# A change to a kernel

A Trainium2 kernel in raw Bass. Each change is traced through the code before it is run; then its result is given, and at the end why.

## The inputs

From the reference program:

~~~python
D_MODEL = 1024
BATCH = 1
SEQ = 256
DEPTH = 2
HEAD_DIM = 64
N_HEADS_SB = 8
N_HEADS_RET = 8
N_HEADS_SWA = 16
N_KV_SWA = 4
WINDOW = 128
Q_BLOCK = 128
RET_CHUNK = 128
ROPE_THETA = 10000.0
N_GROUPS = 4
EXPERTS_PER_GROUP = 8
N_EXPERTS = N_GROUPS * EXPERTS_PER_GROUP
TOP_K_IN_GROUP = 2
D_EXPERT = 512
MOE_BLOCK = 256
EPS = 1e-6
W_SB = N_HEADS_SB * HEAD_DIM
W_RET = N_HEADS_RET * HEAD_DIM
IN_AB = 3 * W_SB + 4 * W_RET
OUT_AB = W_SB + W_RET
W_Q_SWA = N_HEADS_SWA * HEAD_DIM
W_KV_SWA = N_KV_SWA * HEAD_DIM
IN_C = W_Q_SWA + 2 * W_KV_SWA
N_EVEN = (DEPTH + 1) // 2
N_ODD = DEPTH // 2
kernel_name = 'hybrid_sb_retnet_swa_hmoe'
_drawn_inputs = setup_inputs
def setup_inputs(seed: int = 0) -> dict:
    key = jax.random.key(seed)
    ks = jax.random.split(key, 20)
    f32 = jnp.float32
    nrm = lambda k, shape, fan_in: jax.random.normal(k, shape, f32) * (fan_in ** -0.5)
    return {
        'x': jax.random.normal(ks[0], (BATCH, SEQ, D_MODEL), f32),
        'attn_norm_g': 1.0 + 0.02 * jax.random.normal(ks[1], (DEPTH, D_MODEL), f32),
        'ffn_norm_g': 1.0 + 0.02 * jax.random.normal(ks[2], (DEPTH, D_MODEL), f32),
        'w_in_ab': nrm(ks[3], (N_EVEN, D_MODEL, IN_AB), D_MODEL),
        'w_out_ab': nrm(ks[4], (N_EVEN, OUT_AB, D_MODEL), OUT_AB),
        'ret_gn_g': 1.0 + 0.02 * jax.random.normal(ks[5], (N_EVEN, W_RET), f32),
        'w_in_c': nrm(ks[6], (N_ODD, D_MODEL, IN_C), D_MODEL),
        'b_in_c': 0.02 * jax.random.normal(ks[7], (N_ODD, IN_C), f32),
        'sinks': 0.5 * jax.random.normal(ks[8], (N_ODD, N_HEADS_SWA), f32),
        'w_out_c': nrm(ks[9], (N_ODD, W_Q_SWA, D_MODEL), W_Q_SWA),
        'b_out_c': 0.02 * jax.random.normal(ks[10], (N_ODD, D_MODEL), f32),
        'w_group': nrm(ks[11], (DEPTH, D_MODEL, N_GROUPS), D_MODEL),
        'w_expert_router': nrm(ks[12], (DEPTH, D_MODEL, N_EXPERTS), D_MODEL),
        'w_gate': nrm(ks[13], (DEPTH, N_EXPERTS, D_MODEL, D_EXPERT), D_MODEL),
        'w_up': nrm(ks[14], (DEPTH, N_EXPERTS, D_MODEL, D_EXPERT), D_MODEL),
        'w_down': nrm(ks[15], (DEPTH, N_EXPERTS, D_EXPERT, D_MODEL), D_EXPERT),
        'final_norm_g': 1.0 + 0.02 * jax.random.normal(ks[16], (D_MODEL,), f32),
    }
def setup_inputs(seed=0):
    import zlib
    import numpy as np
    out = dict(_drawn_inputs(seed))
    spreads = {}
    factors = {'sinks': 4.896, 'final_norm_g': 2.864}
    for name, (base, spread) in spreads.items():
        noise = np.random.default_rng([zlib.crc32(name.encode()), seed]).standard_normal(out[name].shape)
        drawn = base * np.exp(spread * noise) if base else spread * noise
        out[name] = __import__('jax').numpy.asarray(drawn.astype(out[name].dtype))
    for name, factor in factors.items():
        out[name] = (out[name] * factor).astype(out[name].dtype)
    return out
~~~

## The kernel

This version passes the check below. Parts that the changes do not touch are left out, as marked.

~~~python
from contextlib import ExitStack
import numpy as np
import concourse.bass as bass
from concourse import mybir
F32 = mybir.dt.float32
I32 = mybir.dt.int32
ALU = mybir.AluOpType
ACT = mybir.ActivationFunctionType
AX_X = mybir.AxisListType.X
P = 128
D = 1024
S = 256
NB = S // P
KD = D // P
HD = 64
HALF = 512
DEPTH = 2
SB_HEADS = 8
SB_GROUPS = SB_HEADS // 2
RET_HEADS = 8
TRI = 384
AB_IN = 7
AB_UNITS = AB_IN + 2
SWA_HEADS = 16
KV_HEADS = 4
C_IN = 3
C_UNITS = C_IN + 2
C_COLS = [2 * HALF, 0, HALF]
C_CHUNKS = [0, 2, 4, 6, 1, 3, 5, 7]
C_LOW, C_HIGH = AB_UNITS + 1, AB_UNITS + 2
EXPERTS = 32
GROUPS = 4
PER_GROUP = EXPERTS // GROUPS
DE = 512
MH = DE // P
CAP = 32
QUAD = P // CAP
PASSES = S // CAP
QUADS = EXPERTS // QUAD
QUAD_UNITS = 3 * QUAD
ROUTER = GROUPS + EXPERTS
RING = 7
LOOP = 8
PARKED = 3
# ... lines 45 to 50 stand in the diff
PER_QUAD = 5
LOGIT_PITCH = 64
DESK = 2112
STORE = RING * UNIT + SPARE * UNIT + DESK
ARENA = STORE - RING * UNIT
EPS = 1e-6
BIG = 1e30
FAR = 1024
LEAST = float(np.finfo(np.float32).tiny)
NORMS = 2 * DEPTH + 1
EARLY = {"ident": 128, "before": 128, "neg_from": 128, "cos": NB * HD, "sin": NB * HD}
LATE = {"router": DEPTH * KD * ROUTER, "gn_gain": 4, "swa_mask": TRI, "slots": 2 * CAP, "ahead_of": PER_GROUP * PER_GROUP,
        "out_bias": KD}
def by_chunk(rows):
    return rows.reshape(-1, P, KD).transpose(1, 0, 2).reshape(P, -1)
def chunk_columns(w):
    return np.ascontiguousarray(w.reshape(D, P, KD).transpose(0, 2, 1).reshape(D, D))
def out_units_by_halves(w):
    return np.ascontiguousarray(w.reshape(2, 4, P, 2, HALF).transpose(0, 2, 3, 1, 4).reshape(2, P, UNIT))
def down_by_chunk(w):
    return np.ascontiguousarray(w.reshape(DEPTH, EXPERTS, DE, P, KD).swapaxes(3, 4).reshape(DEPTH, EXPERTS, DE, D))
def experts_aside(w):
    return np.ascontiguousarray(w.reshape(DEPTH, QUADS, QUAD, P, UNIT).swapaxes(2, 3))
def chunks_aside(w):
    return np.ascontiguousarray(w.reshape(DEPTH, QUADS, QUAD, P, KD, DE).transpose(0, 1, 3, 4, 2, 5))
def column_units(w, cols):
    return np.ascontiguousarray(np.stack([w[:, c:c + HALF].reshape(P, KD, HALF) for c in cols]))
def rotary_columns(w):
    cols = np.arange(AB_IN * HALF)
    order = [[j + i for i in (0, 2, 1, 3)] for j in range(0, RET_HEADS, 4)]
    for u in (3, 4):
        unit = [u * HALF + h * HD + half * (HD // 2) + np.arange(HD // 2) for four in order for half in range(2) for h in four]
        cols[u * HALF:(u + 1) * HALF] = np.concatenate(unit)
    return np.ascontiguousarray(w[:, cols])
def rope_by_feature():
    f32 = np.float32
    inv = f32(10000.0) ** (-np.arange(0, HD, 2, dtype=f32) / f32(HD))
    ang = np.arange(S, dtype=f32)[None, :] * np.tile(inv, P // (HD // 2))[:, None]
    return np.concatenate([np.cos(ang), np.sin(ang)], 1).astype(f32)
def tables(attn_norm_g, ffn_norm_g, final_norm_g, ret_gn_g, w_group, w_expert_router, b_out_c):
    f32 = np.float32
    p, c = np.arange(P)[:, None], np.arange(P)[None, :]
    before = (p < c).astype(f32)
    inv = f32(10000.0) ** (-np.arange(0, HD, 2, dtype=f32) / f32(HD))
    ang = np.arange(S, dtype=f32)[:, None] * inv[None, :]
    cos, sin = np.cos(ang), np.sin(ang)
    cos2 = np.concatenate([cos, cos], 1).reshape(NB, P, HD).transpose(1, 0, 2).reshape(P, -1)
    sin2 = np.concatenate([-sin, sin], 1).reshape(NB, P, HD).transpose(1, 0, 2).reshape(P, -1)
    gains = by_chunk(np.concatenate([np.stack([attn_norm_g, ffn_norm_g], 1).reshape(2 * DEPTH, D), final_norm_g[None]]))
    early = np.concatenate([np.eye(P, dtype=f32), before, before - 1, cos2, sin2], 1)
    log_g = np.log(f32(1.0) - f32(2.0) ** (f32(-5.0) - np.arange(RET_HEADS, dtype=f32)))
    ahead = np.arange(S, dtype=f32)[None, None, :] - np.arange(P, dtype=f32)[:, None, None]
    decay = np.where(ahead >= 0, np.exp(log_g[None, :, None] * np.maximum(ahead, 0)), 0) * HD ** -0.5
    decay = np.concatenate([decay, decay[:, :, 0:P]], 2)
    diag = np.where(c <= p, 0, BIG)
    swa = np.concatenate([diag, np.where(c > p, 0, BIG), diag], 1)
    one, other = np.arange(PER_GROUP)[:, None], np.arange(PER_GROUP)[None, :]
    ahead_of = np.where(other < one, -LEAST, np.where(other > one, 0, BIG))
    row = np.concatenate([np.arange(1, CAP + 1), np.arange(FAR, FAR + CAP), ahead_of.reshape(-1)])
    router = np.concatenate([w_group, w_expert_router], 2).reshape(DEPTH, P, KD, ROUTER)
    router = router.transpose(1, 0, 2, 3).reshape(P, -1)
    gn_gain = ret_gn_g[0].reshape(4, P).T
    late = np.concatenate([router, gn_gain, swa, np.tile(row, (P, 1)), by_chunk(b_out_c)], 1)
    return gains.astype(f32), early.astype(f32), late.astype(f32), decay.reshape(P, -1).astype(f32)
def hybrid_trunk(nc, b_in_c, sinks, w_gate, w_up, w_down, xT, w_ab, w_c, wo_ab, wo_c, gain_table, early_table,
                 late_table, decay_table, rope_table, out):
    ctx = ExitStack()
    with ctx:
# ... lines 119 to 121 left out
        def sem(name):
            return ctx.enter_context(nc.semaphore(name))
# ... lines 124 to 142 left out
        rounds = sb("rounds", [1, DEPTH, 4], I32)
        store = sb("store", [P, STORE])
        ring = store[:, 0:RING * UNIT].rearrange("p (s n) -> p s n", s=RING)
        arena = store[:, RING * UNIT:STORE]
# ... lines 147 to 149 left out
        def carve(*shape, at=None):
            n = int(np.prod(shape))
            lo = pos[0] if at is None else at
            if at is None:
                pos[0] += n
            assert lo + n <= ARENA
            v = arena[:, lo:lo + n]
# ... lines 157 to 161 left out
        def spare(i):
            return 0 if i == SPARE - 1 else UNIT + DESK + i * UNIT
        DESK_END = UNIT + DESK
        pos[0] = UNIT
# ... lines 166 to 170 left out
        assert pos[0] <= spare(0) + UNIT
# ... lines 172 to 174 left out
        assert pos[0] <= spare(1) + UNIT
        pos[0] = spare(2)
        sb_qT, sb_kT, r_v, r_w = carve(SB_GROUPS, S), carve(SB_GROUPS, S), carve(NB, HALF), carve(2, TRI)
        assert pos[0] <= spare(2) + UNIT
# ... lines 179 to 181 left out
        assert pos[0] <= spare(3) + UNIT
# ... lines 183 to 187 left out
                   5: flat(r_gate).rearrange("p (k n) -> p k n", k=4), 6: flat(rope_a).rearrange("p (k n) -> p k n", k=4)}
        r_oT = r_sq.rearrange("p b c -> p (b c)").rearrange("p (c n) -> p c n", c=4)
        pos[0] = UNIT
        c_v, c_pT = carve(NB, KV_HEADS * HD), carve(2, TRI)
        c_min, c_sum, c_den = (carve(SWA_HEADS, NB) for _ in range(3))
        assert pos[0] <= DESK_END
        pos[0] = spare(0)
        c_in, c_a, c_b, c_k = (carve(NB, HALF) for _ in range(4))
        assert pos[0] <= spare(0) + UNIT
        pos[0] = spare(1)
        c_bin, c_kT = carve(C_IN * HALF), carve(KV_HEADS, S)
        c_x_all, c_x_rest, c_x_high = (carve(4, P) for _ in range(3))
        assert pos[0] <= spare(1) + UNIT
        pos[0] = spare(2)
        c_s, c_p = carve(2, TRI), carve(4, TRI)
        c_qT = [carve(4, S), hr[:].rearrange("p b k c -> p (b k c)")[:, 0:4 * S].rearrange("p (k n) -> p k n", k=4)]
        c_x_apart = carve(4, P)
        assert pos[0] <= spare(2) + UNIT
        x_sums[1] = (c_x_all, c_x_rest, c_x_high, c_x_apart)
        for u in (C_LOW, C_HIGH):
            w_mixed[u] = hr[:].rearrange("p b k c -> p (b k c)")[:, 4 * S:8 * S].rearrange("p (k n) -> p k n", k=4)
        pos[0] = spare(3)
        c_q, attT = carve(NB, D), carve(KD, S)
        pos[0] = UNIT
        pick, pick_w = carve(NB, P), carve(NB, P)
        e_h, e_hT = carve(DE), carve(MH, P)
        pick_wT = carve(S)
        assert pos[0] <= DESK_END
        e_y = hg[:].rearrange("p k n -> p (k n)")[:, 0:D].rearrange("p (k c) -> p k c", k=KD)
        xeT = hg[:].rearrange("p k n -> p (k n)")[:, D:D + KD * P].rearrange("p (k n) -> p k n", k=KD)
        early_rows = [flat(hT[:])[:, 0:D], flat(hT[:])[:, D:2 * D]]
        last_y = xeT.rearrange("p (e j) n -> p e j n", e=QUAD)
        last_wT = e_y.rearrange("p (e j) n -> p e (j n)", e=QUAD)
        squared = hr[:].rearrange("p b k c -> p (b k c)").rearrange("p (k n) -> p k n", k=KD)
        outT = squared
        spent = [0]
        def small(*shape):
            n = int(np.prod(shape))
            v = tmp[:, spent[0]:spent[0] + n]
            spent[0] += n
            if len(shape) == 2:
                v = v.rearrange("p (a b) -> p a b", a=shape[0])
            if len(shape) == 3:
                v = v.rearrange("p (a b c) -> p a b c", a=shape[0], b=shape[1])
            return v
        g_max, g_sum, e_first, e_second, e_ratio, e_den, gate1, gate2 = (small(NB) for _ in range(8))
        g_log, g_less, g_exp, g_rank, g_room, g_hot = (small(NB, GROUPS) for _ in range(6))
        e_own, chosen = (small(NB, GROUPS, PER_GROUP) for _ in range(2))
        g_ahead = small(NB * GROUPS, GROUPS)
        own, own_rank, hot1, hot2, own1, own2 = (small(NB, PER_GROUP) for _ in range(6))
        own_ahead = small(NB * PER_GROUP, PER_GROUP)
        slot_rstd = small(1)
        fullest, fullest_all, fullest_of = small(1), small(1), small(NB)
        more = small(PASSES - 1)
        gn_sum, gn_rstd = small(NB, RET_HEADS), small(NB, RET_HEADS)
        spot = {}
        for table, parts in ((early, EARLY), (late, LATE)):
            lo = 0
            for name, n in parts.items():
                spot[name] = table[:, lo:lo + n]
                lo += n
        ident, before, neg_from = spot["ident"], spot["before"], spot["neg_from"]
        cos = spot["cos"].rearrange("p (b c) -> p b c", b=NB)
        sin = spot["sin"].rearrange("p (b c) -> p b c", b=NB)
        router = spot["router"].rearrange("p (l k n) -> p l k n", l=DEPTH, k=KD)
        gn_gain, swa_mask, out_bias = spot["gn_gain"], spot["swa_mask"], spot["out_bias"]
        slots, far_slots = spot["slots"][:, 0:CAP], spot["slots"][:, CAP:2 * CAP]
# ... lines 255 to 261 stand in the diff
        ones_set = sem("ones_set")
        dve_step, act_step, pool_step = sem("dve_step"), sem("act_step"), sem("pool_step")
        h_done = sem("h_done")
        h_put = sem("h_put")
        scaled = sem("scaled")
        squares = sem("squares")
        summed = sem("summed")
        dve_chunks = sem("dve_chunks")
        ms_done = sem("ms_done")
        ms_out = sem("ms_out")
        rooted = sem("rooted")
        spread_done = sem("spread_done")
        over_rms_done = sem("over_rms_done")
        router_scaled = sem("router_scaled")
        hr_turned = sem("hr_turned")
        hr_done = sem("hr_done")
        out_ready = sem("out_ready")
        out_done = sem("out_done")
        sevens = {n: sem("sevens_" + n) for n in ("w_turned", "product", "kept", "kept_last", "whole")}
        ab = {n: sem("ab_" + n) for n in (
            "used", "qk_evac", "act_evac", "rope_mul", "roped", "z", "log1p", "softplus", "cum", "expw",
            "weights", "av", "cat", "rope_shift", "inner", "decayed", "ret_o", "oT", "ret_turned",
            "gn", "gn_squared", "gn_gated", "gn_var", "gn_root", "gn_turned", "gn_cat", "out")}
        w_landed = [sem(f"mixer_weights_landed{i}") for i in range(RING)]
        cc = {n: sem("c_" + n) for n in (
            "used", "biased", "roped", "k_turned", "k", "q_turned", "q", "scores", "masked",
            "prob", "sink", "sink_exp", "inverse", "p_scaled", "p_turned", "pT_even", "pT_odd", "o", "att", "rows_used", "out")}
        parked = [sem(f"parked{i}") for i in range(PARKED)]
        once = {n: sem("routing_" + n) for n in (
            "logits", "gates", "pick_low", "second", "second_exp",
            "chosen", "ranked", "fullest", "fullest_row", "rounds")}
        early_up = [sem(f"early_up{j}") for j in range(2)]
        moe = []
        for l in range(DEPTH):
            m = {n: sem(f"m{l}_{n}") for n in (
                "gathered", "xe", "xe_high", "silu", "hidden", "h_turned", "hT", "low_used",
                "low_landed", "pickT", "pickT_sb", "y_low", "y_high", "pick", "pick_w", "used", "combined")}
            m["landed"] = [sem(f"m{l}_landed{i}") for i in range(LOOP)]
            moe.append(m)
        out_v = out.rearrange("(p k) n -> p k n", k=KD)
        FIRST_CHUNKS = [slice(0, 2), slice(2, 4), slice(4, KD)]
        wo_c_v = wo_c.rearrange("(u c p) n -> u p c n", u=2, p=P)
        H_BANKS = [0, 1, 2, 3]
        C_IN_BANKS = [[6, 7], [2, 3], [0, 1]]
        C_TURN_BANK, C_VALUE_BANK = 6, 7
        LAST_BANKS = [4, 5, 6, 7]
        LOGIT_BANK, SUM_BANK, FULLEST_BANK = 6, 7, 5
        RANKS, FULLEST, APART, SUMS = 2 * LOGIT_PITCH, 256, 384, 448
        def as_in(t):
            return t.rearrange("p (k n) -> p k n", k=KD)
        def as_out(t):
            return t.rearrange("p (c n) -> p c n", c=4)
        def home(s):
            return ring[:, s, :] if s < RING else arena[:, spare(s - RING):spare(s - RING) + UNIT]
        def homes(s, n):
            return store[:, s * UNIT:(s + n) * UNIT]
        def slot_in(s):
            return as_in(home(s))
        def slot_out(s):
            return as_out(home(s))
        def slot_halves(s):
            return home(s).rearrange("p (h c n) -> p h c n", h=2, c=4)
        def out_rows(l, s):
            if l == 0:
                return lambda c, k: slot_halves(s)[:, k // 4, c, k % 4 * P:(k % 4 + 1) * P]
            return lambda c, k: slot_out(s)[:, c, k * P:(k + 1) * P]
        LOOP_SLOTS = [[3, 4, 5, 6, RING + 3, 0, 1, 2]] * DEPTH
        PARK_SLOTS = [RING, RING + 1, RING + 2]
# ... lines 330 to 339 left out
        def singly(i):
            return i == 0 or isinstance(i[1], int) and i == (0, 0)
        def landing(i, j):
            if singly(i):
# ... lines 344 to 368 left out
            return spread(t[:, :, bass.ds(QUAD * i, QUAD)], CAP)
        before2 = before.unsqueeze(1).broadcast_to([P, 2, P])
        def chunk_of(banks, k):
            return bank[banks[k % 4]][:, (k // 4) * S:(k // 4 + 1) * S]
        SQUARES = [0, KD, 2 * KD, 2 * KD + KD // 2, 3 * KD + KD // 2]
        SCALED = SQUARES
        ACT_CHUNKS, DVE_CHUNKS = (0, 4, 1, 5), (2, 6, 3, 7)
        assert C_CHUNKS == [k for both in zip(ACT_CHUNKS, DVE_CHUNKS) for k in both]
        C_PIECES = [slice(0, 2), slice(2, 4), slice(4, KD)]
        ACT_LAST, DVE_LAST = (0, 4, 1, 5, 2, 6), (3, 7)
        FIRST_GATHERS = [((0,), 4), ((1,), 5), ((2,), 7), ((3,), 4), ((4, 5), 5), ((6, 7), 7)]
        ranked_in = [bank[LOGIT_BANK][:, RANKS:RANKS + EXPERTS], bank[7][:, 0:EXPERTS]]
        def hr_bank(b, high):
            return bank[(7, 4)[b] if high else 4 + b]
        SEVENS = (2, 5, 6, C_LOW, C_HIGH)
        SEVEN_BANKS = {2: (0, 1, 3), 5: (2, 3, 1), 6: (0, 1, 2), C_LOW: (2, 3, 4), C_HIGH: (0, 1, 2)}
        PRODUCTS, TURNS, KEPT = 6, 3, 3
        LO, HI = slice(0, S), slice(S, HALF)
        def x_quarter(l, b, high):
            chunks = slice(high, KD, 2) if l else slice(4 * high, 4 * high + 4)
            return hg[:, chunks, b * P:(b + 1) * P]
        def c_raw(u):
            return c_q[:, :, (u - C_LOW) * HALF:(u - C_LOW + 1) * HALF]
        def w_quarter(u, high, right):
            unit = slot_in(u % RING if u < AB_UNITS else c_slot(u - AB_UNITS))
            return unit[:, 4 * high:4 * high + 4, HI if right else LO]
        def head_rows(t, head, chunk=None):
            off = (head % 2) * HD
            return t[off:off + HD, head // 2 if chunk is None else chunk, :]
        block = ctx.enter_context(nc.Block())
        @block.sync
        def _(sp):
            weights = (w_gate, w_up, w_down)
            def units(l, quad, j, n=1):
                kind, at = divmod(j, QUAD)
                return weights[kind][l, quad][:, at * UNIT:(at + n) * UNIT]
            def units_of(l, quad, j, n=1):
                kind, at = divmod(j, QUAD)
                return weights[kind][l, bass.ds(quad, 1)].rearrange("a p n -> p (a n)")[:, at * UNIT:(at + n) * UNIT]
            def load(l, quad, j, k):
                sp.dma_start(home(LOOP_SLOTS[l][k]), units(l, quad, j)).then_inc(moe[l]["landed"][k], 16)
            def first(l, j):
                load(l, 0, j, ring_place(0, j)[0])
            def part_of_up(l, j, lo, hi, last=False):
                k = ring_place(0, j)[0]
                sp.dma_start(home(LOOP_SLOTS[l][k])[:, lo:hi], units(l, 0, j)[:, lo:hi]).then_inc(
                    moe[l]["landed"][k] if last else early_up[EARLY_UPS[l][j][0]], 16)
            def park(l, n):
                sp.dma_start(home(PARK_SLOTS[n]), units(l, 0, 2 * QUAD + n)).then_inc(parked[n], 16)
            def experts(l):
                m = moe[l]
                last_rows = units(l, 0, QUAD_UNITS - 1)
                sp.wait_ge(once["logits"], l + 1)
                sp.wait_ge(h_put, KD * (l + 1))
                sp.dma_start(flat(hT[:]), last_rows[:, 0:HALF_UNIT]).then_inc(m["low_landed"], 16)
                sp.wait_ge(m["low_used"], 1)
                sp.dma_start(home(LOOP_SLOTS[l][0])[:, 0:HALF_UNIT], last_rows[:, HALF_UNIT:UNIT]).then_inc(m["landed"][0], 16)
                sp.wait_ge(m["low_used"], 2)
                k = ring_place((0, 0), 0)[0]
                sp.dma_start(home(LOOP_SLOTS[l][0])[:, HALF_UNIT:UNIT], units(l, 1, 0)[:, 0:HALF_UNIT]).then_inc(early_up[1], 16)
                sp.wait_ge(m["low_used"], 3)
                sp.dma_start(home(LOOP_SLOTS[l][k])[:, 0:HALF_UNIT], units(l, 1, 0)[:, HALF_UNIT:UNIT]).then_inc(m["landed"][k], 16)
                for j in range(1, QUAD_UNITS):
                    if j == 1:
                        sp.wait_ge(m["low_used"], 4)
                    elif j in (2, 3, 5, 7, 8, 10):
                        sp.wait_ge(m["used"], {2: 2, 3: 3, 5: 4, 7: 6, 8: 6, 10: 7}[j])
                    load(l, 1, j, ring_place((0, 0), j)[0])
# ... lines 437 to 448 stand in the diff
                        k = ring_place((which, 0), kind * QUAD)[0]
                        if which == 0 and kind == 2:
                            sp.wait_ge(m["used"], PER_QUAD * i + 1)
                            sp.dma_start(homes(LOOP_SLOTS[l][k], 2), units_of(l, i % QUADS, 2 * QUAD, 2)).then_inc(m["landed"][k], 16)
                            sp.wait_ge(m["used"], PER_QUAD * i + 2)
                            last_units(i % QUADS, k + 2)
                        elif which == 0 and kind == 1:
                            sp.wait_ge(m["used"], PER_QUAD * i)
                            for lead in (0, 2):
                                sp.dma_start(homes(LOOP_SLOTS[l][(k + lead) % LOOP], 2),
                                             units_of(l, i % QUADS, QUAD + lead, 2)).then_inc(m["landed"][(k + lead) % LOOP], 16)
                        else:
                            sp.wait_ge(m["used"], PER_QUAD * i + (-1, 0, 2)[kind])
                            sp.dma_start(homes(LOOP_SLOTS[l][k], QUAD), units_of(l, i % QUADS, kind * QUAD, QUAD)).then_inc(m["landed"][k], 16)
                with sp.Fori(1, half + 1) as t:
                    quad(2 * t, 1)
                    quad(2 * t + 1, 0)
                return last
            for j, ks in enumerate(FIRST_CHUNKS):
                sp.dma_start(hT[:, ks, :], xT[:, ks, :]).then_inc(x_in[j], 16)
                sp.dma_start(slot_in(0)[:, ks, :], w_ab[0][:, ks, :]).then_inc((*first_in, w_landed[0])[j], 16)
            for u in range(1, AB_UNITS):
                s = u % RING
                if u >= RING:
                    sp.wait_ge(ab["used"], u - RING + 1)
                if u < AB_IN:
                    sp.dma_start(slot_in(s), w_ab[u]).then_inc(w_landed[s], 16)
                else:
                    sp.dma_start(home(s), wo_ab[u - AB_IN]).then_inc(w_landed[s], 16)
            for j, u in ((7, 2), (0, 3), (1, 4), (2, 5), (3, 6)):
                sp.wait_ge(ab["used"], u + 1)
                first(0, j)
            sp.wait_ge(ab["av"], 4)
            park(0, 0)
            sp.wait_ge(ab["decayed"], RET_HEADS)
            park(0, 1)
            sp.wait_ge(ab["ret_o"], 4)
            park(0, 2)
            sp.wait_ge(ab["used"], AB_IN + 1)
            first(0, 5)
            sp.wait_ge(ab["gn_turned"], NB)
            first(0, 4)
            sp.wait_ge(ab["out"], KD // 2)
            part_of_up(0, 6, 0, HALF_UNIT)
            sp.wait_ge(ab["out"], KD)
            part_of_up(0, 6, HALF_UNIT, UNIT, last=True)
            last = experts(0)
            for u in range(C_UNITS):
                if u in (0, 2):
                    sp.wait_ge(moe[0]["used"], PER_QUAD * last + {0: 3, 2: 4}[u])
                if u == C_IN:
                    for j in range(QUAD):
                        if j:
                            sp.wait_ge(moe[0]["used"], PER_QUAD * last + 4 + j)
                        first(1, j)
                if u >= C_IN:
                    sp.wait_ge(cc["used"], u - C_IN + 1)
                if u == 1:
                    for dst, src, n in ((sinks_b[:], sinks, SWA_HEADS), (c_bin, b_in_c, C_IN * HALF)):
                        sp.dma_start(dst, row_bcast(src, n)).then_inc(rows_in, 16)
                if u == 0:
                    for j, ks in enumerate(C_PIECES):
                        sp.dma_start(slot_in(c_slot(u))[:, ks, :], w_c[u][:, ks, :]).then_inc(
                            (*first_in, w_landed[AB_UNITS - RING])[j], 16)
                elif u < C_IN:
                    sp.dma_start(slot_in(c_slot(u)), w_c[u]).then_inc(w_landed[AB_UNITS - RING + u], 16)
                else:
                    sp.dma_start(slot_out(c_slot(u)), wo_c_v[u - C_IN]).then_inc(w_landed[AB_UNITS - RING + u], 16)
# ... lines 517 to 521 left out
            part_of_up(1, 4, 0, HALF_UNIT)
# ... lines 523 to 529 left out
            part_of_up(1, 6, 0, HALF_UNIT)
            sp.wait_ge(cc["rows_used"], 2)
            part_of_up(1, 6, HALF_UNIT, HALF_UNIT + D)
            sp.wait_ge(cc["out"], KD)
            part_of_up(1, 4, HALF_UNIT, UNIT, last=True)
            part_of_up(1, 6, HALF_UNIT + D, UNIT, last=True)
# ... lines 536 to 541 left out
        def _(pool):
# ... lines 543 to 564 left out
            for l in range(DEPTH):
# ... lines 566 to 603 left out
        def _(act):
# ... lines 605 to 619 left out
            for k in range(KD):
                for j, ks in enumerate(FIRST_CHUNKS):
                    if k == ks.start:
                        act.wait_ge(x_in[j], 16)
# ... lines 624 to 709 left out
            def experts(l):
# ... lines 711 to 773 left out
                for e in range(QUAD):
                    act.wait_ge(m["used"], PER_QUAD * (last + 1) + e)
                    act.activation(flat(last_y[:, e]), bank[LAST_BANKS[e]][:, 0:S], ACT.Copy).then_inc(m["y_high"], 1)
                    if l == DEPTH - 1 and e == 0:
# ... lines 778 to 854 left out
        def _(pe):
            def turn(dst, src):
                return pe.transpose(dst, src, ident)
# ... lines 858 to 986 left out
            def stick_sums(g):
# ... lines 988 to 991 left out
                for s in range(2):
                    dst, t = bank[4 + 2 * (g % 2) + s], sb_w[:, 2 * (g % 2) + s, :]
                    for cols, src, m in (((0, S), (0, S), neg_from), ((P, S), (S, TRI), neg_ones[:]),
                                         ((S, TRI), (S, TRI), neg_from)):
                        op = pe.matmul(dst[:, cols[0]:cols[1]], m, t[:, src[0]:src[1]], start=False, stop=True,
# ... lines 997 to 1058 left out
            def logits_of(l, k):
# ... lines 1060 to 1062 left out
                for b in range(NB):
                    lo = b * LOGIT_PITCH
                    op = pe.matmul(bank[LOGIT_BANK][:, lo:lo + ROUTER], hT[:, k, b * P:(b + 1) * P],
# ... lines 1066 to 1115 left out
                for c in range(4):
                    op = turn(of_block(bank[6 + b], c), r_c[:, b, c * P:(c + 1) * P])
                op.then_inc(ab["gn_turned"], 1)
                if b == 0:
                    out_proj(0, catT, out_rows(0, 0), 0, range(26, 28))
            out_proj(0, catT, out_rows(0, 0), 0, range(28, 32)).then_inc(ab["used"], 1)
            pe.wait_ge(w_landed[(AB_IN + 1) % RING], 32)
            pe.wait_ge(ab["gn_cat"], 2)
            out_proj_high(0, catT, out_rows(0, 1), ab["out"])
            def experts(l):
                m = moe[l]
                pe.wait_ge(once["chosen"], l + 1)
                one = chosen.rearrange("p b g e -> p (b g e)")
                pe.matmul(ranked_in[0], ranker[:], one[:, 0:EXPERTS], start=False, stop=True,
                          skip_group_check=True).then_inc(once["ranked"], 1)
                pe.matmul(ranked_in[1], ranker[:], one[:, EXPERTS:NB * EXPERTS], start=True, stop=False, skip_group_check=True)
                pe.matmul(ranked_in[1], ones[:], one[:, 0:EXPERTS], start=False, stop=True,
                          skip_group_check=True).then_inc(once["ranked"], 1)
                pe.wait_ge(hr_done, 8 * l + 4)
                def gather(i):
                    pe.wait_ge(m["pick"], i + 1)
                    for high in range(2):
                        for k in range(4):
                            for b in range(NB):
                                op = pe.matmul(of_block(bank[4 + high], k), hr[:, b, 4 * high + k, :], pick[:, b, :],
                                               start=(b == 0), stop=(b == NB - 1))
                        op.then_inc(m["gathered"], 1)
                def gather_first(part):
                    chunks, at = FIRST_GATHERS[part]
                    if part == 1:
                        pe.wait_ge(ms_out, 2 * l + 2)
                    for place, k in enumerate(chunks):
                        for b in range(NB):
                            if part == 0:
                                pe.wait_ge((once["pick_low"], m["pick"])[b], (l + 1, 1)[b])
                            op = pe.matmul(of_block(bank[at], place), hr[:, b, k, :], pick[:, b, :],
                                           start=(b == 0), stop=(b == NB - 1))
                    op.then_inc(m["gathered"], 1)
                def first_gates():
                    def gates(lo, hi, copied, count):
                        pe.wait_ge(m[copied], count)
                        return four(0, 0, bank[6], xeT, KD, slice(0, DE), part=(lo, hi))
                    gather_first(0)
                    gather_first(1)
                    gates(0, 1, "xe", 1).then_inc(m["low_used"], 1)
                    gather_first(2)
                    gather_first(3)
                    gates(1, 2, "xe", 2).then_inc(m["low_used"], 1)
                    gates(2, 3, "xe_high", 1).then_inc(m["low_used"], 1)
                    gates(3, 4, "xe", 3).then_inc(m["used"], 1)
                    gather_first(4)
                    gather_first(5)
                    gates(4, 6, "xe_high", 2).then_inc(m["low_used"], 1)
                    gates(6, 8, "xe_high", 3).then_inc(m["used"], 1)
                def four(place, kind, dst, lhsT, steps, cols, part=None):
                    def slot(j):
                        return LOOP_SLOTS[l][ring_place(place, j)[0]]
                    unit = {}
                    for s in range(QUAD if kind == 2 else 0):
                        j = QUAD * kind + s
                        if place == 0 and j - 2 * QUAD < PARKED:
                            pe.wait_ge(parked[j - 2 * QUAD], 16 * (l + 1))
                            unit[s] = slot_out(PARK_SLOTS[j - 2 * QUAD])
                        else:
                            k, loads = landing(place, j)
                            pe.wait_ge(m["landed"][k], 16 * loads)
                            unit[s] = slot_out(slot(j))
                    if place == 0 and kind == 2:
# ... lines 1184 to 1189 stand in the diff
                            k, loads = landing(place, c)
                            pe.wait_ge(m["landed"][k], 16 * loads)
                            if place != 0 and singly(place) and c == 0:
                                which, loads = SECOND_QUAD
                                pe.wait_ge(early_up[which], 16 * (loads if l else 1))
                            if place == 0 and c in EARLY_UPS[l]:
                                which, loads = EARLY_UPS[l][c]
                                pe.wait_ge(early_up[which], 16 * loads)
                        for s in range(QUAD):
                            rows = slice(s * CAP, (s + 1) * CAP)
                            if kind < 2:
                                half = home(slot(c))[:, q % 2 * HALF_UNIT:(q % 2 + 1) * HALF_UNIT]
                                if place != 0 and singly(place) and c == 0:
                                    half = (home(LOOP_SLOTS[l][0])[:, HALF_UNIT:UNIT], home(slot(0))[:, 0:HALF_UNIT])[q]
                                moving = half[:, s * DE:(s + 1) * DE]
                            elif place == 0 and s == QUAD - 1:
                                moving = (*early_rows, unit[s][:, 0, :], unit[s][:, 1, :])[q][:, cols]
                            else:
                                moving = unit[s][:, q, cols]
                            op = pe.matmul(dst[rows, :], lhsT[:, q, rows], moving,
                                           start=(q == 0), stop=(q == steps - 1))
                    return op
                def halves(place, kind, dst, ready=()):
                    for high in range(2):
                        for signal, count in ready[high:high + 1]:
                            pe.wait_ge(signal, count)
                        four(place, kind, dst, xeT, KD, slice(0, DE), part=(4 * high, 4 * high + 4)).then_inc(m["used"], 1)
                def turn_weights(i):
                    pe.wait_ge(m["pick_w"], i)
                    pe.wait_ge(m["hidden"], i)
                    for b in range(NB):
                        op = turn(of_block(bank[7], b), pick_w[:, b, :])
                    op.then_inc(m["pickT"], 1)
                def combine(i):
                    pe.wait_ge(m["y_low"], i)
                    pe.wait_ge(m["y_high"], i)
                    pe.wait_ge(m["pickT_sb"], i)
                    for k in range(KD):
                        pe.matmul(chunk_of(H_BANKS, k), e_y[:, k, :], pick_wT, start=False, stop=False,
                                  skip_group_check=True)
                def last_down(e, t):
                    k, loads = landing((0, t), 2 * QUAD + e)
                    unit = slot_out(LOOP_SLOTS[l][ring_place((0, 0), 2 * QUAD + e)[0]])
                    if e == QUAD - 1:
                        pe.wait_ge(m["low_landed"], 16 * (t + EARLY_LOADS))
                    else:
                        pe.wait_ge(m["landed"][k], 16 * loads)
                    if e == 0:
                        pe.wait_ge(m["pickT_sb"], n)
# ... lines 1239 to 1244 stand in the diff
                                           by_strip[:, s], start=(q == 0), stop=(q == MH - 1))
                    op.then_inc(m["used"], 1)
                def last_weights():
                    pe.wait_ge(m["pick_w"], n)
                    for e in range(QUAD):
                        for b in range(NB):
                            for s in range(QUAD):
                                op = pe.matmul(of_block(bank[4 + e // 2], 2 * (e % 2) + b)[s * CAP:(s + 1) * CAP, :],
                                               pick_w[:, b, e * CAP:(e + 1) * CAP], ident, start=True, stop=True)
                    op.then_inc(m["pickT"], 1)
                def last_combine(e):
                    pe.wait_ge(m["y_high"], n + e)
                    for j in range(2):
                        for s in range(QUAD):
                            rows = slice(s * CAP, (s + 1) * CAP)
                            op = pe.matmul(chunk_of(H_BANKS, s + 4 * j), last_y[rows, e, j, :], last_wT[rows, e, :],
                                           start=False, stop=e == QUAD - 1, skip_group_check=True)
                    if e == QUAD - 1:
                        op.then_inc(m["combined"], 1)
                def quad(i, place, first=False, second=False, final=False):
                    if not first:
                        turn_weights(i)
                    if final:
                        combine(i)
                        last_weights()
                        stay_busy(24, ident, ones[:])
                    if first:
                        first_gates()
                        pe.wait_ge(rooted, 2 * l + 2)
                        for b in range(NB):
                            pe.matmul(bank[FULLEST_BANK][:, SUMS:SUMS + 1], pick[:, b, :], rstd[:, 2 * l + 1, b:b + 1],
                                      start=(b == 0), stop=(b == NB - 1))
                        pe.wait_ge(once["fullest"], l + 1)
                        pe.transpose(bank[FULLEST_BANK][0:1, FULLEST:FULLEST + P], fullest, ident).then_inc(once["fullest_row"], 1)
                    else:
                        pe.wait_ge(m["hT"], i)
                        halves(place, 0, bank[6], ready=((m["xe"], i + 3), (m["xe_high"], i + 3)))
                        pe.wait_ge(m["pickT_sb"], i)
                    halves(place, 1, bank[7])
                    if not first:
                        pe.wait_ge(m["y_low"], i)
                        pe.wait_ge(m["y_high"], i)
                    if first:
                        pe.wait_ge(once["rounds"], l + 1)
                        pe.wait_ge(hr_done, 8 * l + 8)
                    if not final:
                        gather(i + 1)
                    pe.wait_ge(m["hidden"], i + 1)
                    for mh in range(MH):
                        op = turn(of_block(bank[6], mh), e_h.rearrange("t (p m) -> t m p", m=MH)[:, mh, :])
                    op.then_inc(m["h_turned"], 1)
                    if final:
                        stay_busy(7, ident, ones[:])
                    if second:
                        pe.wait_ge(h_put, KD * (l + 1))
                    if not first and not final:
                        combine(i)
                    pe.wait_ge(m["hT"], i + 1)
                    if final:
                        for e in range(QUAD):
                            last_down(e, half)
                            if e:
                                last_combine(e - 1)
                        last_combine(QUAD - 1)
                        return
                    pe.wait_ge(m["xe"], i + 4)
                    pe.wait_ge(m["xe_high"], i + 4)
                    four(place, 2, bank[4], e_hT, MH, slice(0, HALF))
                    four(place, 2, bank[5], e_hT, MH, slice(HALF, D)).then_inc(m["used"], 1)
# ... lines 1314 to 1345 left out
            def turn_q(j):
# ... lines 1347 to 1349 left out
                for c in range(4):
                    for b in range(NB):
                        lo = (c % 2) * S + b * P
                        op = turn(bank[4 + c // 2][:, lo:lo + P], c_q[:, b, j * HALF + c * P:j * HALF + (c + 1) * P])
# ... lines 1354 to 1392 left out
            def out_chunk(pair, lo, hi):
                part, c = divmod(pair, 4)
                if lo == 0:
                    pe.wait_ge(cc["att"], pair + 1)
                if pair == 0 and lo == 0:
                    pe.wait_ge(sevens["kept_last"], SEVENS.index(C_HIGH) + 1)
                    pe.wait_ge(sevens["whole"], SEVENS.index(C_HIGH) + 1)
                if c == 0 and lo == 0:
                    pe.wait_ge(w_landed[AB_UNITS - RING + 3 + part], 32)
                return out_proj(1, attT, out_rows(1, c_slot(3 + part)), part, [4 * k + c for k in range(lo, hi)])
# ... lines 1403 to 1459 left out
        def _(dve):
# ... lines 1461 to 1503 left out
            def add_kept(u, out, src, b):
                return dve.scalar_tensor_tensor(out=out, in0=src, scalar=rstd[:, 2 * (u // AB_UNITS), b:b + 1], in1=out,
# ... lines 1506 to 1558 left out
            def rotate(v):
# ... lines 1560 to 1562 left out
                for j in range(2):
                    src = bank[2 * ((3 + v) % 2) + j][:]
                    ps, pn = src.ap[0]
                    other = bass.AP(src.tensor, src.offset + S, [[ps, pn], [-S, 2], [1, S]])
                    halves = [t[:, j, :].rearrange("p (a n) -> p a n", a=2) for t in (rope_a, rope_b)]
                    cosines, sines = (r_rope[:, i:i + 1, :].broadcast_to([P, 2, S]) for i in range(2))
                    dve.tensor_tensor(halves[0], src.rearrange("p (a n) -> p a n", a=2), cosines, ALU.mult)
# ... lines 1570 to 1926 left out
def kernel(**inputs):
# ... lines 1928 to 1931 left out
    for name in ("w_gate", "w_up"):
        arrays["in_" + name] = chunks_aside(np.asarray(inputs[name])).reshape(DEPTH, QUADS, P, QUAD * UNIT)
    arrays["in_w_down"] = experts_aside(down_by_chunk(np.asarray(inputs["w_down"]))).reshape(DEPTH, QUADS, P, QUAD * UNIT)
# ... lines 1935 to 1947 left out
~~~

## The check

Each version is built for the chip and then run in the instruction-level simulator with its race detector on. The run must end, and the outputs must be finite and agree with the reference within bounds. A version can fail by a data race, a semaphore race, a deadlock, NaN or inf, wrong values, a read of memory that it has not written, or a refusal by the build. The simulator fills memory that was never written with NaN and refuses most reads of bytes that still belong to an earlier tile. The race detector takes semaphore waits and drains, with what follows from them, as order. Queue order serves between TensorE's matmuls and transposes, except in the row-tile case below; on another engine it does not order a compute instruction's write after an earlier compute instruction's read, whatever the distance. It also counts as data races, when nothing orders them, two engines on one PSUM bank and 32-partition quadrant, reads included; two matmuls from different row tiles of one tiling mode into one bank and quadrant; and two Pool instructions in which different Q7 cores both read or both write the same 16 partitions, the cores being counted from each operand's start partition. A wait on an engine's compute instruction covers its earlier compute instructions. Most reads of SBUF or PSUM bytes last written under another tensor's name are refused, padding included.

## Change 1, to the kernel above

~~~diff
--- before.py
+++ after.py
@@ -45,6 +45,7 @@
 UNIT = 4096
 SPARE = 4
 HALF_UNIT = UNIT // 2
+EIGHTHS = 704
 EARLY_LOADS = 1
 EARLY_UPS = ({6: (0, 1)}, {4: (0, 2), 6: (1, 3)})
 SECOND_QUAD = (1, 4)
@@ -255,7 +256,8 @@
         ahead_of = spot["ahead_of"].rearrange("p (e j) -> p e j", e=PER_GROUP)
         bank = [ctx.enter_context(nc.psum_tensor(f"bank{i}", [P, HALF], F32)) for i in range(8)]
         gains_in, early_in, late_in = sem("gains_in"), sem("early_in"), sem("late_in")
-        x_in = [sem(f"x_in{j}") for j in range(3)]
+        eighths_in = [sem(f"x_part{l}_then_eighths_of_layer{l}_in") for l in range(DEPTH)]
+        x_in = [*eighths_in, sem("x_in2")]
         first_in = [sem(f"first_unit_in{j}") for j in range(2)]
         decay_in, rope_in = sem("decay_in"), sem("rope_in")
         rows_in = sem("bias_rows_in")
@@ -437,12 +439,15 @@
                 sp.wait_ge(once["rounds"], l + 1)
                 last = sp.value_load(rounds[0:1, l, 1:2], min_val=QUADS - 1, max_val=QUADS * PASSES - 1)
                 half = sp.value_load(rounds[0:1, l, 3:4], min_val=QUADS // 2 - 1, max_val=QUADS * PASSES // 2 - 1)
+                def in_eighths(v):
+                    return v.rearrange("(a b) n -> a b n", a=8)
                 def last_units(quad, k):
                     src = units_of(l, quad, QUAD_UNITS - 2, 2)
                     sp.dma_start(home(LOOP_SLOTS[l][k]), src[:, 0:UNIT]).then_inc(m["landed"][k], 16)
-                    for lo, landed in ((0, m["low_landed"]), (HALF_UNIT, m["landed"][k + 1])):
-                        sp.dma_start(home(LOOP_SLOTS[l][k + 1])[:, lo:lo + HALF_UNIT],
-                                     src[:, UNIT + lo:UNIT + lo + HALF_UNIT]).then_inc(landed, 16)
+                    for lo, hi, landed in ((0, HALF_UNIT, m["low_landed"]), (HALF_UNIT, UNIT - EIGHTHS, m["landed"][k + 1])):
+                        sp.dma_start(home(LOOP_SLOTS[l][k + 1])[:, lo:hi], src[:, UNIT + lo:UNIT + hi]).then_inc(landed, 16)
+                    sp.dma_start(home(LOOP_SLOTS[l][k + 1])[:, UNIT - EIGHTHS:UNIT],
+                                 in_eighths(src[:, 2 * UNIT - EIGHTHS:2 * UNIT])).then_inc(eighths_in[l], 16)
                 def quad(i, which):
                     sp.compute_val((i % QUADS) * (QUAD * D * DE) * 4)
                     for kind in range(3):
@@ -1184,6 +1189,8 @@
                         pe.wait_ge(m["low_landed"], 16 * EARLY_LOADS)
                     if place != 0 and place[0] == 0 and kind == 2:
                         pe.wait_ge(m["low_landed"], 16 * (place[1] + EARLY_LOADS))
+                        if not singly(place):
+                            pe.wait_ge(eighths_in[l], 16 * (place[1] + 1))
                     for q in range(*(part or (steps,))):
                         c = QUAD * kind + q // 2
                         if kind < 2 and q % 2 == 0 and (singly(place) or q == 0 or q == 4 and kind == 1 and place[0] == 0):
@@ -1239,6 +1246,8 @@
                     for q in range(MH):
                         if e == QUAD - 1 and q == MH // 2:
                             pe.wait_ge(m["landed"][k], 16 * loads)
+                        if e == QUAD - 1 and q == MH - 1:
+                            pe.wait_ge(eighths_in[l], 16 * (t + 1))
                         by_strip = unit[:, q, :].rearrange("p (j s n) -> p s j n", j=2, s=QUAD)
                         for s in range(QUAD):
                             op = pe.matmul(bank[LAST_BANKS[e]][s * CAP:(s + 1) * CAP, 0:S], e_hT[:, q, e * CAP:(e + 1) * CAP],
~~~

### Trace

**Step 1. The hunks.**
- Constant: `EIGHTHS = 704`, a column count within a 4096-column unit.
- Semaphores: `x_in` is now `[*eighths_in, sem("x_in2")]`. The semaphores of x parts 0 and 1 also serve as `eighths_in[0]` and `eighths_in[1]`.
- SP `last_units`: the last unit lands in three pieces, columns 0–2048 (`low_landed`), 2048–3392 (`landed[k + 1]`) and 3392–4096 (`eighths_in[l]`). The third has its source viewed as `[8, 16, 704]`.
- PE `four`: an added wait on `eighths_in[l]` for kind 2, place `(0, t)`, not singly.
- PE `last_down`: an added wait at `e == QUAD - 1`, `q == MH - 1`.

**Step 2. Semaphore list.** DEPTH is 2, so `eighths_in` holds two and `x_in` still has length 3. `for j, ks in enumerate(FIRST_CHUNKS)` uses j = 0, 1, 2, each present. The number of semaphores allocated is 3 before and 3 after, so the change adds none to the pool.

**Step 3. Do the three pieces cover the unit exactly?** UNIT is 4096 and HALF_UNIT is 2048.
- Piece one: destination 0:2048, source UNIT+0 : UNIT+2048.
- Piece two: lo = 2048, hi = 4096 − 704 = 3392. Destination 2048:3392, source 6144:7488.
- Piece three: destination 3392:4096, source 2·4096 − 704 = 7488 to 8192.

`src` is two units wide (`units_of(l, quad, QUAD_UNITS - 2, 2)`, 8192 columns), so 7488:8192 is inside it. There is no gap, no overlap and no shift.

**Step 4. The source view.** `units_of` yields `[128, n]`, and `in_eighths` splits its rows 128 = 8·16 into `[8, 16, 704]`. Row a·16+b meets destination partition a·16+b in flat order, so the data is not permuted. Is a partition moved through a later dim on the SBUF side, which would mis-address? The destination is the plain slice `home(...)[:, UNIT - EIGHTHS:UNIT]`, `[128, 704]` with partitions in dim 0. The split is on the DRAM source alone, where the Trainium skill's DMA page directs such blocking to be done.

The two sides have different dim lists with 90112 elements each. The same page describes copies whose two sides are split differently, and it picks the engine count from both sides' slowest dims. Whether this builder compares shapes is not printed, and it remains a small risk.

**Step 5. Completion of the third piece.** As written, the slowest dims are 8 and 128, but the page takes them as the instruction carries them, so k is left open. By the Trainium skill's DMA page, the k engines add 1 each when their data has landed, and the sequencer writes the remaining 16 − k at once. A count short of the full 16 proves nothing, so the question is whether any wait can be met early by a mix of two DMAs. The whole piece is 128 rows of 2816 bytes, far from the descriptor limit.

**Step 6. Counts.** On `eighths_in[l]`, x part l adds 16 at the start. `quad(2 * t + 1, 0)` then runs `last_units` once per trip, t = 1..half, with +16 each. After trip t the full count is 16 + 16t = 16(t+1).
- Trip t = 1: PE at place (0, 1) waits 16·2 = 32, which is x plus load 1.
- Trip t = 2: 48, load 2.
- Last, t = half, smallest 3: `last_down(e, half)` waits 16·4 = 64, load 3.

`low_landed` has one early load and then one per trip, and its existing wait is `16 * (place[1] + EARLY_LOADS)`, the same progression. Layer 1 uses `eighths_in[1]`, which carries only its own x part, so layer 0's trip count does not enter.

**Step 7. Place (0, 0).** The second quad's last unit is loaded whole by `load(l, 1, j, ...)` on `landed`. `if not singly(place)` skips the new wait there, so no wait looks for an absent load. Places `(1, t)` load kind 2 with one DMA of QUAD units through the `else` branch, and the enclosing `place[0] == 0` excludes them.

**Step 8. Can different increments meet one wait?** ACT waits `x_in[j] >= 16` at the start. Could an eighths load supply those 16? Trip 1's load is issued only after SP passes `once["rounds"]`, and the reading of x that ACT does stands far upstream of the logits and rounds. The intermediate producers are partly left out, but the layer's data depends on x. So x part l is complete before the first eighths DMA is issued.

Between loads t and t+1: SP issues load t+1 after `m["used"] >= PER_QUAD * i + 2` with i = 2t+3. PE waits for the eighths of t in quad 2t+1 before that quad's last `used`. Since 5·(2t+3)+2 lies beyond 5·(2t+2), load t has fully landed. At most one load is in flight per semaphore, so no increment of load t+1 can stand in for load t.

**Step 9. Reads in the loop.** `four` with kind 2 reads `unit[s][:, q, cols]`, all 4096 columns over q = 0..3. Before the q loop stand the waits on `landed[k]` (2048–3392), `low_landed` (0–2048) and `eighths_in[l]` (3392–4096). Each of the two column halves repeats them. `landed[k + 1]` still gets exactly one +16 per load, so `loads` keeps its meaning.

**Step 10. Reads in the last quad.** `last_down` at e = 3: q covers columns 1024q to 1024q+1023. `low_landed` precedes q = 0 and 1. `landed[k]` comes at q = 2 (2048–3071). q = 3 reads 3072–4095, of which 3072–3391 are under `landed[k]` and 3392–4095 under the new wait at `q == MH - 1` = 3. The wait stands before the `for s` matmuls, so no tail byte is read early.

**Step 11. Overwrites.** Piece three is issued after the same `sp.wait_ge(m["used"], PER_QUAD * i + 2)` as its two neighbours, so earlier readers of the slot are covered as for piece two. The next write of that slot, by the next trip, waits on `used`. PE raises that trip's count only after passing the eighths wait, so no DMA write of the tail can still be in flight.

**Step 12. Deadlock.** Piece three is issued straight after piece two with no wait between, and SP waits on nothing new. PE's new waits depend on a DMA already queued whenever its `landed[k + 1]` sibling is, so no cycle arises. `place[1] + 1` is the same expression form as `place[1] + EARLY_LOADS`.

**Step 13. Weighing.** The riskiest new access is the q = 3 read of columns 3392–4095 in `last_down`, closed by `pe.wait_ge(eighths_in[l], 16 * (t + 1))`. The shared semaphore closes by the +16 of x matching the `+ 1`. The remaining doubt is the unequal dim lists of the new DMA and the unseen waits on `x_in`. The forecast is a pass.

Verdict before the run: it passes the check (chance of passing: 84 in 100).

### Result

The version passed the check.

## Why change 1 passed

A near version was refused by the build:

~~~text
AssertionError: Cannot rearrange SBTensorHandle or PSumTensorHandle across different partitions
  line 470, in experts: quad(2 * t + 1, 0)
  line 459, in quad: last_units(i % QUADS, k + 2)
  line 449, in last_units: sp.dma_start(in_eighths(home(LOOP_SLOTS[l][k + 1])[:, UNIT - EIGHTHS:UNIT]),
  line 443, in in_eighths: return v.rearrange("(a b) n -> a b n", a=8)
~~~

From that version to this one:

~~~diff
--- before.py
+++ after.py
@@ -447,5 +447,5 @@
                     for lo, hi, landed in ((0, HALF_UNIT, m["low_landed"]), (HALF_UNIT, UNIT - EIGHTHS, m["landed"][k + 1])):
                         sp.dma_start(home(LOOP_SLOTS[l][k + 1])[:, lo:hi], src[:, UNIT + lo:UNIT + hi]).then_inc(landed, 16)
-                    sp.dma_start(in_eighths(home(LOOP_SLOTS[l][k + 1])[:, UNIT - EIGHTHS:UNIT]),
+                    sp.dma_start(home(LOOP_SLOTS[l][k + 1])[:, UNIT - EIGHTHS:UNIT],
                                  in_eighths(src[:, 2 * UNIT - EIGHTHS:2 * UNIT])).then_inc(eighths_in[l], 16)
                 def quad(i, which):
~~~

The easiest place to break is the new third DMA. Its rows are cut into `[8, 16, 704]`, and 128 rows times 704 columns is 90112 elements on both sides.

This version cuts only the source, `in_eighths(src[:, 2 * UNIT - EIGHTHS:2 * UNIT])`, which comes from a weight array in DRAM. The destination stays a plain slice, `home(LOOP_SLOTS[l][k + 1])[:, UNIT - EIGHTHS:UNIT]`, with its 128 partitions in dim 0.

The near version wrapped that destination too, as `in_eighths(home(LOOP_SLOTS[l][k + 1])[:, UNIT - EIGHTHS:UNIT])`. The build stopped inside `in_eighths`, at `v.rearrange("(a b) n -> a b n", a=8)`, with "Cannot rearrange SBTensorHandle or PSumTensorHandle across different partitions". The only lines that differ are that destination, so the message names the cause.

The builder rule comes from the message. The Trainium skill's DMA page shows why such a rule is useful: the partition of an SBUF side is taken from dim 0 alone, later steps stay inside that row, and such blocking belongs on the DRAM side or in separate DMAs. A chip run of the near version, had it been built, is not run.

The trace in hindsight. Step 4 decided it: it put the split on the DRAM source, kept partitions in dim 0 of the destination, and counted 90112 elements, which recounts correctly. The pass settles its open doubt: the builder accepts the unequal dim lists.

The counts of step 6 also hold: 16 from the x part plus 16 per trip gives 32, 48 and, at the smallest `half` of 3, 64.

Steps resting on left-out lines: step 6 takes the PE trip order as given, step 8 the other waits on `x_in`, and step 11 the slots that `ring_place` yields; the pass shows no fault from these in the simulator. The engine count in step 5 is not shown by the run.

To carry over. When a DMA is reshaped so that its outermost dim is a chosen size, check that the row split is made on the DRAM side and that the SBUF side keeps all its partitions in dim 0.
